# A change to a kernel

A Trainium2 kernel in raw Bass for eight cores. Each change is traced through the code before it is run; then its result is given, and at the end why.

## The inputs

From the reference program:

~~~python
D_MODEL = 2048
BATCH = 2
SEQ = 8192
DEPTH = 1
HEAD_DIM = 128
BLOCK = 128
EPS = 1e-6
DIL_PATTERNS = ((128, 1), (512, 4), (2048, 16))
N_GROUPS = len(DIL_PATTERNS)
A_HEADS_PER_GROUP = 8
A_HEADS = N_GROUPS * A_HEADS_PER_GROUP
A_WIDTH = A_HEADS * HEAD_DIM
A_OUT = A_HEADS_PER_GROUP * HEAD_DIM
B_Q_HEADS = 16
B_KV_HEADS = 2
B_GROUP = B_Q_HEADS // B_KV_HEADS
B_WINDOW = 128
B_Q_WIDTH = B_Q_HEADS * HEAD_DIM
B_KV_WIDTH = B_KV_HEADS * HEAD_DIM
D_FF = 4 * D_MODEL
N_ATTN_HEADS = B_Q_HEADS + A_HEADS
OFF_QA = 0
OFF_KA = OFF_QA + A_WIDTH
OFF_VA = OFF_KA + A_WIDTH
OFF_QB = OFF_VA + A_WIDTH
OFF_KB = OFF_QB + B_Q_WIDTH
OFF_VB = OFF_KB + B_KV_WIDTH
OFF_GA = OFF_VB + B_KV_WIDTH
OFF_GB = OFF_GA + D_MODEL
IN_COLS = OFF_GB + D_MODEL
kernel_name = "hybrid_dilated_swa_sink_gated_block"
def setup_inputs(seed: int = 0) -> dict:
    key = jax.random.key(seed)
    ks = jax.random.split(key, 15)
    f32 = jnp.float32
    def w(k, shape, fan_in):
        return jax.random.normal(k, shape, f32) * (fan_in ** -0.5)
    def gain(k, shape):
        return 1.0 + 0.1 * jax.random.normal(k, shape, f32)
    return {
        "x": jax.random.normal(ks[0], (BATCH, SEQ, D_MODEL), f32),
        "norm1_g": gain(ks[1], (DEPTH, D_MODEL)),
        "w_in": w(ks[2], (DEPTH, D_MODEL, IN_COLS), D_MODEL),
        "q_norm_a": gain(ks[3], (DEPTH, HEAD_DIM)),
        "k_norm_a": gain(ks[4], (DEPTH, HEAD_DIM)),
        "q_norm_b": gain(ks[5], (DEPTH, HEAD_DIM)),
        "k_norm_b": gain(ks[6], (DEPTH, HEAD_DIM)),
        "sinks_b": 0.5 * jax.random.normal(ks[7], (DEPTH, B_Q_HEADS), f32),
        "w_branch_a": w(ks[8], (DEPTH, A_OUT, D_MODEL), A_OUT),
        "w_branch_b": w(ks[9], (DEPTH, B_Q_WIDTH, D_MODEL), B_Q_WIDTH),
        "w_out": w(ks[10], (DEPTH, D_MODEL, D_MODEL), D_MODEL),
        "norm2_g": gain(ks[11], (DEPTH, D_MODEL)),
        "w_ff1": w(ks[12], (DEPTH, D_MODEL, D_FF), D_MODEL),
        "w_ff2": w(ks[13], (DEPTH, D_FF, D_MODEL), D_FF),
    }
~~~

## The kernel

This version passes the check below. Parts that the changes do not touch are left out, as marked.

~~~python
import math
from contextlib import ExitStack
from dataclasses import dataclass
import numpy as np
import ml_dtypes
import concourse.bass as bass
import concourse.mybir as mybir
from concourse.bass_utils import run_bass_kernel_spmd
F32 = mybir.dt.float32
BF16 = mybir.dt.bfloat16
AF = mybir.ActivationFunctionType
ALU = mybir.AluOpType
D = 2048
NCH = 16
TOWN = 2048
TEXT = 4096
DFF = 8192
EPS = 1e-6
NEG = -1.0e9
N_CORES = 8
OFF_QA, OFF_KA, OFF_VA, OFF_QB, OFF_KB, OFF_VB, OFF_GA, OFF_GB = 0, 3072, 6144, 9216, 11264, 11520, 11776, 13824
IN_COLS = 15872
class Grp:
    def __init__(self, name, d, halo, nheads):
        self.name, self.d, self.halo, self.nheads = name, d, halo, nheads
        self.start = TOWN - halo
        self.L = (halo + TOWN) // d
        self.Lq = TOWN // d
        self.nb = self.Lq // 128 + 1
        self.nblk = d * self.nb
        self.ktot = halo + TOWN
# ... lines 32 to 34 left out
GB = Grp("b", 1, 128, 2)
AGRPS = [GA0, GA1, GA2]
def alibi_slopes():
    i = np.arange(1, 41, dtype=np.float32)
    return (2.0 ** (-8.0 * i / 40)).astype(np.float32)
NPIECE = 84
KPIECE = 52
NV = {"a0": 8, "a1": 8, "a2": 8, "b": 2}
STEPS, NG, TAIL, LEAD = 160, 128, 16, 8
def gate_steps():
    weight = [4 if s % 20 in range(4, 12) else 3 for s in range(STEPS)]
    total, done, acc, out = sum(weight), 0, 0, []
    for x in weight:
        acc += x
        want = acc * (NG - TAIL - LEAD) // total
        out.append(want - done)
        done = want
    return out
class Area:
    def __init__(self, nc, base, limit):
        self.nc, self.base, self.limit, self.n = nc, base, limit, 0
    def at(self, name, shape, dtype, off):
        nbytes = int(np.prod(shape[1:])) * (4 if dtype == F32 else 2)
        assert off % 32 == 0 and self.base + off + nbytes <= self.limit, (name, off, nbytes)
        self.n += 1
        return self.nc.alloc_sbuf_tensor_at(f"{name}_{self.n}", list(shape), dtype, offset=self.base + off)
def ap_of(t):
    return t if isinstance(t, bass.AP) else t[:]
def custom_ap(base_ap, extra_off, dims):
    a = ap_of(base_ap)
    return bass.AP(a.tensor, a.offset + extra_off, [list(a.ap[0])] + [list(x) for x in dims])
class Q:
    def __init__(self, eng):
        self.eng, self.seen = eng, {}
    def wait_ge(self, sem, value):
        if self.seen.get(sem.name, 0) < value:
            self.seen[sem.name] = value
            self.eng.wait_ge(sem, value)
# ... lines 73 to 94 left out
    def __init__(self, n, limits):
        self.free, self.usable, self.limits = list(range(n)), set(range(n)), limits
        self.of, self.use, self.next = {}, {}, 0
        self.total = [0] * 16
# ... lines 99 to 112 left out
NOST = 6
class Plan:
    def __init__(self):
# ... lines 116 to 126 left out
        self.gz_stored = [[] for _ in range(32)]
        self.slot_done = {}
        self.slot_last = {}
        self.upto = KPIECE
# ... lines 131 to 133 left out
        self.v_stored = {}
        self.nk = 0
    def add(self, kind, **kw):
        it = Item(kind, **kw)
        self.order.append(it)
        return it
    def load(self, upto=KPIECE):
        for p in self.slots.fill(upto):
            s = self.slots.of[p]
            self.add("wload", i=p, stage=s, n=self.slots.use[p], mm=self.slot_done.get(s, ()))
    def release(self, pieces, mm):
        for p, ev in zip(pieces, mm):
            s = self.slots.of[p]
            self.slot_done[s] = ev
            self.slot_last[s] = len(self.order)
            if s in self.slots.usable:
                self.slots.free.append(s)
        self.load(self.upto)
    def main_bank(self):
        b = self.main % self.ring
        self.main += 1
        return b
    def flush(self):
        while self.pending:
            it = self.pending.pop(0)
            if it.kind == "ep":
                lo, cnt = self.sum_ring
                b = lo + self.nsum % cnt
                self.nsum += 1
                it.sum_bank, it.sum_free = b, self.bank_free[b]
                self.bank_free[b] = ("f_ln", it.n)
            self.order.append(it)
# ... lines 166 to 168 left out
        it = Item("val", n=self.nv, g=g, i=blk, pieces=pieces, ncols=ncols, col0=col0, bank=bank, t0=t0,
                  bank_free=self.bank_free[bank], stage=s, stage_use=self.stage_uses[s])
# ... lines 171 to 180 left out
    def proj(self, piece, t0, n, dst, **kw):
        self.nf += 1
        b = self.main_bank()
        it = Item("proj", n=self.nf, pieces=(piece,), t0=t0, ncols=n, bank=b, bank_free=self.bank_free[b],
                  job=dst, **kw)
        self.order.append(it)
        self.flush()
        self.add("proj2", job=it)
        self.bank_free[b] = ("f_out", self.nf)
        self.pending.append(Item("ep", n=self.nf, job=it))
# ... lines 191 to 195 left out
        it = Item("gate", n=self.ng, i=i // 4, j=i % 4, pieces=(piece,), bank=b, bank_free=self.bank_free[b],
                  stage=s, stage_use=self.z_uses[s])
# ... lines 198 to 208 left out
    def put_out(self, it, idx):
        s = self.no % NOST
        self.no += 1
        it.stage, it.stage_use, it.pieces = s, self.o_uses[s], (idx,)
        self.o_uses[s] += 1
        self.o_stored[idx].append((s, 16 * self.o_uses[s]))
    def add_pv(self, st):
        g, h, _, is_b, slot, _ = UNITS[st // 4]
        it = self.add("pv", i=st // 4, j=st % 4, n=st)
        if is_b:
            self.put_out(it, slot)
        return [(h, c) for c in range(4)] if g is GA2 and st % 4 == 3 else []
    def add_fin(self, h, c):
        self.put_out(self.add("fin", i=h, j=c), h)
    def build(self):
        self.norm_stage()
        self.key_stage()
        self.tail = Tail(self)
        self.attention_stage()
        self.tail.tail_slots(self)
    def norm_stage(self):
        self.load(4)
# ... lines 231 to 233 left out
        def va(sl, j):
            nonlocal vb
            self.values(GA2, j, tuple(4 * sl + i for i in range(4)), 512, 512 * sl, vb % 4)
            vb += 1
        def tr(j):
            for half in range(2):
                b = 4 + (2 * j + half) % 4
                self.add("tr", i=j, j=half, bank=b, bank_free=self.bank_free[b])
                self.bank_free[b] = ("x_tc1", j + 1) if half else ("x_tc0", j + 1)
# ... lines 243 to 257 left out
        for s, ev in ((8, ("x_norm", 32)), (9, ("x_norm", 32)), (10, ("x_tr", 64))):
            self.slot_done[s] = ev
        self.load()
        for j in range(28, 32):
# ... lines 262 to 264 left out
    def halo_head(self, g, h, piece):
        s = self.nk % 2
        self.nk += 1
        for t in range(0, g.halo, 512):
            self.proj(piece, g.start + t, min(512, g.halo), ("k", g, s, t), first=t == 0, stage_use=self.k_uses[s])
        self.k_uses[s] += 1
        self.k_stored[g.name, h] = (s, 16 * self.k_uses[s])
        self.pending.append(Item("kstore", n=self.nf, g=g, i=h, stage=s))
        self.release((piece,), [("f_mm", self.nf)])
# ... lines 274 to 296 left out
                    gk, h = heads.pop(0)
                    self.cols.append(("c", OFF_KA + (1024 if gk is GA1 else 0) + 128 * h, 0))
                    self.halo_head(gk, h, pc)
                    pc += 1
                if nblock % 5 == 3 and ncomb < 12:
                    self.add("tcomb", i=ncomb)
                    ncomb += 1
            self.v_stored[g.name] = list(self.stage_uses)
            self.release(pieces, [("v_mm", self.nv)] * len(pieces))
        self.values_done = ("v_mm", self.nv)
        for gk, h in heads:
            self.halo_head(gk, h, pc)
            self.cols.append(("c", OFF_KB + 128 * h, 0))
            pc += 1
        self.flush()
        self.halo_done = ("f_mm", self.nf)
        for x in range(4):
            self.add("tcomb", i=12 + x)
        assert ncomb == 12 and pc == KPIECE
        self.nf_halo = self.nf
    def attention_stage(self):
        nk = self.tail.nk
        f0 = self.nf_halo
        self.key_banks = list(self.bank_free)
        self.v_total, self.k_total = list(self.stage_uses), list(self.k_uses)
        for q in range(nk):
            self.add("kquad", i=q)
        for u in range(3):
            self.add("qload", i=u)
        for g in (GA0, GA1, GA2, GB):
            self.add("kload", g=g, i=0)
            self.add("vload", g=g, i=0)
        self.add("restore")
        self.add("esx")
        self.ring, self.z_slots = 4, 6
        self.bank_free = [("f_out", f0 + 4 * nk - 4)] * 3 + [("f_out", f0 + 4 * nk)] * 3 + [("f_ln", f0 + 4 * nk)] * 2
        self.attn_free = list(self.bank_free)
        old = self.slots
        self.slots = Slots(7, {})
        self.slots.of, self.slots.use, self.slots.next = old.of, old.use, KPIECE
        self.slots.free = [6, 0, 1, 2, 3, 4, 5]
        self.key_total = list(old.total)
        self.slots.total = [old.total[k] + self.tail.key_uses[k] if k < TSLOT else old.total[k] for k in range(16)]
        for s in range(6):
            self.slot_done[s] = ("prod", self.tail.prod[nk - 1, "P4"])
        self.upto = NPIECE
        self.load(NPIECE)
        def job(i):
            p = KPIECE + i // 4
            self.gate(i, p)
            if i % 4 == 3:
                self.release((p,), [("g_mm", self.ng)])
        per_step = gate_steps()
        ng = 0
        for i in range(LEAD):
            if i in (1, 2):
                self.add("kend", i=i - 1)
            elif i in (3, 4):
                self.add("prep", i=i - 3)
            job(i)
            ng += 1
        fin = []
        for st in range(STEPS):
            u, f = divmod(st, 4)
            self.add("scores", i=u, j=f, n=st)
            if st > 0:
                fin += self.add_pv(st - 1)
            if fin:
                self.add_fin(*fin.pop(0))
            if f == 1 and u >= 1:
                if u + 1 < NU:
                    self.add("prep", i=u + 1)
                g, h, _, is_b, _, bj = UNITS[u - 1]
                if u + 2 < NU:
                    self.add("qload", i=u + 2, n=u)
                if not is_b and h < 7:
                    self.add("kload", g=g, i=h + 1, n=u)
                    self.add("vload", g=g, i=h + 1, n=u)
                elif is_b and bj == 7:
                    self.add("kload", g=GB, i=1, n=u)
                    self.add("vload", g=GB, i=1, n=u)
            for _ in range(per_step[st]):
                job(ng)
                ng += 1
        self.add_pv(STEPS - 1)
        for h, c in fin:
            self.add_fin(h, c)
        self.add("oload")
        for i in range(ng, NG):
            if i == NG - 8:
                self.add("tload")
            if i == NG - 6:
                self.add("ocomb")
            if i == NG - 3:
                self.add("tsum")
            job(i)
        assert self.slots.next == NPIECE
TSLOT = 12
PAIRS = []
for i_ in range(4):
    for g_ in (GA2, GA0, GA1):
        PAIRS.append(("k", g_, (2 * i_, 2 * i_ + 1)))
PAIRS.append(("k", GB, (0, 1)))
for i_ in range(4):
    h_ = 2 * i_
    PAIRS += [("q", GA0, (5 * h_, 5 * h_ + 5)), ("q", GB, (5 * h_ + 3, 5 * h_ + 4)), ("q", GA1, (5 * h_ + 1, 5 * h_ + 6)),
              ("q", GB, (5 * h_ + 8, 5 * h_ + 9)), ("q", GA2, (5 * h_ + 2, 5 * h_ + 7))]
NKQ = 2 * len(PAIRS)
B11, B21, B22, T1, T2, T3, T4 = range(7)
PRODUCT = {"P1": (0, "A11", B11, True), "P2": (0, "A12", B21, False), "P6": (1, "S2", T2, True),
           "P7": (1, "A21", T3, False), "P4": (1, "A22", T4, False), "P5": (2, "S1", T1, True),
           "P3": (2, "S4", B22, False)}
BRANCH = {"a11": (6, "Wa0", 0), "a12": (7, "Wa0", 1), "a21": (6, "Wa1", 0), "a22": (7, "Wa1", 1)}
QUARTER = {"11": (0, 0), "12": (0, 1), "21": (1, 0), "22": (1, 1)}
@dataclass
class Quad:
    i: int
    p: int
    kind: str
    n: int
    s: int
    kd: int
    ke: int
    ku: int
    ka: int
    kc: int
    src: int
class Tail:
    def __init__(self, plan):
        self.quads = [Quad(i, i % 2, "K", i // 2, 0, 0, 0, 0, 0, 0, 0) for i in range(NKQ)]
        self.nk = NKQ
        nd = ne = nu = na = ncb = 0
        for p in range(2):
# ... lines 430 to 439 left out
        self.ws = [4 * (q.i // 2) if q.kind == "K" else 2 * NKQ + 4 * (q.i - NKQ) for q in self.quads]
        self.prod, nprod = {}, 0
        for q in self.quads:
            for i, name in self.products(q):
                if name[0] != "s":
                    nprod += 1
                    self.prod[i, name] = nprod
        self.slot, self.slot_use, self.slot_free = {}, {}, {}
        old = sorted(range(TSLOT // 2), key=lambda s: plan.slot_last[s])
        self.key_uses = self.assign(self.quads[:NKQ], [2 * s + x for s in old for x in range(2)])
        self.key_first = dict(plan.slot_done)
    def tail_slots(self, plan):
        old = sorted(range(TSLOT // 2), key=lambda s: plan.slot_last[s])
        self.assign(self.quads[NKQ:], [2 * s + x for s in old for x in range(2)])
    def assign(self, quads, first):
        freed = []
        for q in quads:
            for i, name in self.products(q):
                at = self.quads[i]
                if name in PRODUCT and (at.kind != "K" or at.p):
                    freed.append((i, PRODUCT[name][1], self.prod[i, name]))
                elif name in ("a12", "a22"):
                    freed.append((i, BRANCH[name][1], self.prod[i, name]))
        uses, n = [0] * TSLOT, 0
        for q in quads:
# ... lines 465 to 482 left out
    def blocks(self, q):
        return ["A21", "A22", "A11", "A12"] + (["Wa0", "Wa1"] if q.kind == "D" else [])
    def products(self, q):
        if q.kind == "K":
            names = [(q.i, "P1")]
            if q.i:
                names += [(q.i - 1, "P4"), (q.i - 1, "s22")]
# ... lines 490 to 492 left out
            return names + ([(q.i, "P4")] if q.i == NKQ - 1 else [])
        names = [(q.i, "P1")]
        if q.i > NKQ and self.quads[q.i - 1].kind != "D":
            names.append((q.i - 1, "P4"))
# ... lines 497 to 501 left out
def area_of(n):
    return (n + 6) % 8
SLOPES = alibi_slopes()
UNITS = []
# ... lines 506 to 510 left out
NU = len(UNITS)
def attn_blocks(g, f):
    if g.d == 1:
        return [(128 * (4 * f + j), 4 * f + j, 4 * f + j + 1, 4 * f + j, 4 * f + j + 1) for j in range(4)]
    if g.d == 4:
        return [(512 * f + 128 * j, 3 + 4 * f + j if j else f, 4 + 4 * f + j, 5 * f + j, 5 * f + j + 1)
                for j in range(4)]
    return [(128 * r, r, 16 + r, r, 16 + r) for r in range(4 * f, 4 * f + 4)]
def count_steps(kind_of):
    seen, out = {}, []
    for st in range(STEPS):
        k = kind_of(st)
        seen[k] = seen.get(k, 0) + 1
        out.append((k, seen[k]))
    return out
def step_kind(st):
    g = UNITS[st // 4][0]
    return "b" if g is GB else "a0" if g is GA0 else "a12"
STEP_N = count_steps(step_kind)
OUT_FREE = {"b": "o_b", "a0": "o_a0", "a12": "o_add"}
SUM_FREE = {"b": "r_ln", "a0": "d_copy", "a12": "d_add"}
def build_program():
    nc = bass.Bass("TRN2", target_bir_lowering=False, dynamic_dma_scratch_size=4096)
    def dram(name, shape, dt, kind):
        return nc.dram_tensor(name, list(shape), dt, kind=kind).ap()
# ... lines 536 to 563 left out
    order = plan.order
    tail = plan.tail
    quads = tail.quads
    psum = [nc.alloc_psum_tensor(f"bank{i}", [128, 512], F32) for i in range(8)]
    CB = 4224
# ... lines 569 to 575 left out
    g2 = carea.at("g2", [128, NCH], F32, 704)
    st = [carea.at(f"st{i}", [128, 4], F32, 768 + 32 * i) for i in range(3)]
    A = Area(nc, CB + 1216, 229344)
    W0, OWN, HAL = 0, 32768, 98304
    RX = HAL + 65536
    VST = RX + 32768
    G1 = VST + 4096
    RTAB = G1 + 8192
# ... lines 584 to 592 left out
    FREE = RTAB + 2560
# ... lines 594 to 601 left out
    KEYB = {"a0": 4352, "a1": 5120, "a2": 8192, "b": 4352}
# ... lines 603 to 611 left out
    PT = [A.at(f"PT{i}", [128, 1024], BF16, off + 16384 + 2048 * i) for i in range(2)]
# ... lines 613 to 615 left out
    PS = [A.at(f"PS{i}", [128, 512], BF16, (W0 + 31744, off + 20480)[i]) for i in range(2)]
# ... lines 617 to 624 left out
    U = A.at("U", [128, 7, 8, 512], BF16, OWN)
# ... lines 626 to 628 left out
    H = A.at("H", [128, 7, 8, 512], BF16, HAL)
    ACC = HAL + 57344
# ... lines 631 to 636 left out
    S = {}
    es = ExitStack()
    def sems(*names):
        for name in names:
            S[name] = es.enter_context(nc.semaphore(name))
# ... lines 642 to 648 left out
    sems("tcomb", "kc")
    sems("e_c", "e_p", "s_mm", "p_exp", "p_t", "p_s", "pv_mm", "ps_mm", "r_ln", "r_rec", "o_b", "o_a0", "d_copy",
         "o_add", "d_add", "n_ln", "n_rec", "o_fin")
    sems("prod", "wsum", "snap", "t16", "t15", "comb", "ocomb")
    sems("sig", "m_ga", "m_c", "m_gb", "m_add")
    sems("acc_t", "acc11", "acc22", "acc12", "acc21", "h2", "sqe", "sqacc", "hl_hi", "hl_lo", "n2_sum", "n2_ln", "n2_exp", "r2")
    sems("uc", "u_relu", "u_act", "u12", "vmul", "rmul")
    def after(e, ev):
        if ev:
            e.wait_ge(S[ev[0]], ev[1])
    def weight(p):
        return w[plan.slots.of[p]]
    def weight_in(e, p):
        e.wait_ge(S[f"w_in{plan.slots.of[p]}"], 16 * plan.slots.use[p])
    def hsl(c, t0, n):
        if t0 < TOWN:
            return hH[:, t0 // 512, c, t0 % 512:t0 % 512 + n]
        return hO[:, c, t0 - TOWN:t0 - TOWN + n]
    def normed(c, j):
        if j < 16:
            return hH[:, j // 4, c:c + 8, 128 * (j % 4):128 * (j % 4) + 128]
        return hO[:, c:c + 8, 128 * j - TOWN:128 * j - TOWN + 128]
    def perm(tile, d, L, u0, n):
        if d == 1:
            return tile[:, u0:u0 + n]
        return custom_ap(tile, u0 // d, [[1, n // d], [L, d]])
    def step_free(st, names, bank):
        if st == 0:
            return plan.attn_free[bank]
        kind, n = STEP_N[st - 1]
        return names[kind], n
    def head_slots(e, idx, stored, sem):
        for s, v in stored[idx]:
            e.wait_ge(S[f"{sem}{s}"], v)
    nquad = len(quads)
    def prod_done(e, i, name):
        e.wait_ge(S["prod"], tail.prod[i, name])
    def slot_ready(e, q, name):
        ev = tail.slot_free[q.i, name]
        k = tail.slot[q.i, name]
        if ev:
            e.wait_ge(S["prod"], ev[0])
            e.wait_ge(S["wsum"], ev[1])
        elif q.kind == "K":
            after(e, tail.key_first[k // 2])
            after(e, tail.key_first[k] if k in tail.key_first else None)
        else:
            after(e, plan.slot_done[k // 2])
            if k in plan.slot_done:
                after(e, plan.slot_done[k])
    def block_in(e, q, name):
        k = tail.slot[q.i, name]
        old = (plan.key_total if q.kind == "K" else plan.slots.total)[k]
        e.wait_ge(S[f"w_in{k}"], 16 * (old + tail.slot_use[q.i, name]))
    def wblock(q, name):
        return tw[tail.slot[q.i, name]]
    def weight_sum(e, eng, q, x):
        name, a, b, op = (("S1", "A21", "A22", ALU.add), ("S2", "S1", "A11", ALU.subtract),
                          ("A21", "A11", "A21", ALU.subtract), ("S4", "A12", "S2", ALU.subtract))[x]
        for src in (a, b):
            if src[0] == "A":
                block_in(e, q, src)
        e.wait_ge(S["wsum"], tail.ws[q.i] + x)
        if name[0] == "S":
            slot_ready(e, q, name)
        eng.tensor_tensor(out=wblock(q, name)[:], in0=wblock(q, a)[:], in1=wblock(q, b)[:], op=op).then_inc(S["wsum"], 1)
    def head_comb(e, eng, p, y):
        x, half = divmod(y, 2)
        if p:
            prod_done(e, quads[NKQ + 80 * p - 9].i, "P4")
        e.wait_ge(S["ocomb"], 8 * p + y)
        if x == 0:
# ... lines 721 to 735 left out
    NKF = F0 + 4 * NKQ
    def keys_done(e):
        prod_done(e, NKQ - 1, "P4")
        e.wait_ge(S["f_out"], NKF)
        for s in range(4):
            e.wait_ge(S[f"h_out{s}"], 16 * ((NKQ // 2 + 1 - s // 2) // 2))
    def operand(q, op, c):
        if q.kind != "K":
            return (U if q.kind in "EY" else H)[:, op, c, :]
        t = 512 * q.p
        if op in (T2, T3, T4):
            return kT[op][:, c, t:t + 512]
        t += 0 if op in (B11, B21) else 1024
        return hO[:, c + (8 if op in (B21, B22) else 0), t:t + 512]
# ... lines 750 to 764 left out
        by = quads[q.src + c]
# ... lines 766 to 773 left out
    def operand_free(e, q):
        if q.kind == "D" and q.p == 0:
            e.wait_ge(S["g_mm"], NG)
        else:
            prod_done(e, quads[q.i - q.n - 1].i, "P4")
    def nsqacc(q, x):
        return 30 * q.p + max(0, 4 * q.n + x + 1 - 2)
    def pe_program(eng):
# ... lines 782 to 799 left out
        def product(q, name):
# ... lines 801 to 803 left out
            else:
                e.wait_ge(S["wsum"], tail.ws[q.i] + {"S1": 1, "S2": 2, "A21": 3, "S4": 4}[wname])
            if first:
                bank_ready(q, r)
# ... lines 808 to 821 left out
            for c in range(8):
                operand_in(e, q, op, c)
                mm = eng.matmul(psum[3 * (q.i % 2) + r][:, :], lhsT=wblock(q, wname)[:, 128 * c:128 * c + 128],
                                rhs=operand(q, op, c), start=first and c == 0, stop=c == 7,
                                skip_group_check=not first)
            mm.then_inc(S["prod"], 1)
        def key_sum(q, x):
            m = 4 * q.i + ("11", "22", "12", "21").index(x)
            e.wait_ge(S["f_sq"], F0 + m + 1)
            if m < 2:
                after(e, plan.key_banks[6 + m])
                e.wait_ge(S["f_ln"], F0)
            else:
                e.wait_ge(S["f_ln"], F0 + m - 1)
            eng.matmul(psum[6 + m % 2][:, :], lhsT=ones[:], rhs=sq[m % 4][:], start=True,
                       stop=True).then_inc(S["f_sum"], 1)
        e.wait_ge(S["ones"], 1)
        for it in order:
# ... lines 840 to 851 left out
            elif k == "val":
                g, nk = it.g, NCH // len(it.pieces)
                if g is GA2:
                    e.wait_ge(S["x_tc0"], it.i + 1)
# ... lines 856 to 866 left out
                for c in range(NCH):
                    if c % nk == 0:
                        weight_in(e, it.pieces[c // nk])
                    wt = weight(it.pieces[c // nk])
                    mm = eng.matmul(psum[it.bank][:, 0:it.ncols], lhsT=lhs[c],
                                    rhs=wt[:, c % nk * it.ncols:(c % nk + 1) * it.ncols], start=c == 0,
                                    stop=c == NCH - 1)
                mm.then_inc(S["v_mm"], 1)
# ... lines 875 to 886 left out
            elif k == "kquad":
                for i, name in tail.products(quads[it.i]):
                    if name[0] == "s":
                        key_sum(quads[i], name[1:])
# ... lines 891 to 914 left out
            elif k == "scores":
# ... lines 916 to 920 left out
                for role in range(2):
# ... lines 922 to 925 left out
                    for j, x in enumerate(ent):
                        kb = x[1 + role]
                        mm = eng.matmul(psum[4 + role][:, 128 * j:128 * j + 128],
                                        lhsT=Kt[g.name][:, 128 * kb:128 * kb + 128], rhs=Qt[u % 3][:, x[0]:x[0] + 128],
                                        start=True, stop=True)
                    mm.then_inc(S["s_mm"], 1)
            elif k == "pv":
                u, f = it.i, it.j
# ... lines 934 to 947 left out
        def branch(q, name):
# ... lines 949 to 959 left out
            for c in range(8):
                mm = eng.matmul(psum[b][:, :], lhsT=wblock(q, wname)[:, 128 * c:128 * c + 128],
                                rhs=oA[q.p][:, t, c, :], start=c == 0, stop=c == 7)
            mm.then_inc(S["prod"], 1)
        for q in quads[NKQ:]:
            for i, name in tail.products(q):
                if name in BRANCH:
                    branch(quads[i], name)
# ... lines 968 to 976 left out
    def act_program(eng):
        e = Q(eng)
        nb_b = 0
        def key_square(q, x):
            m = 4 * q.i + ("11", "22", "12", "21").index(x)
            if x == "11":
                prod_done(e, q.i, "P2")
                src = psum[3 * (q.i % 2)][:, :]
            else:
                e.wait_ge(S["kc"], 3 * q.i + {"22": 1, "12": 2, "21": 3}[x])
                src = {"22": k15, "12": k16[q.i % 2], "21": ks1[q.i % 2]}[x][:]
            e.wait_ge(S["f_sum"], F0 + m - 3 if m >= 4 else F0)
            e.wait_ge(S["x_norm"], 32)
            eng.activation(out=sq[m % 4][:], in_=src, func=AF.Square).then_inc(S["f_sq"], 1)
        def key_factor(q, x):
            m = 4 * q.i + ("11", "22", "12", "21").index(x)
            r = rb[m % 4]
            e.wait_ge(S["f_sum"], F0 + m + 1)
            e.wait_ge(S["f_out"], F0 + m - 3 if m >= 4 else F0)
            eng.activation(out=r[:], in_=psum[6 + m % 2][:, :], func=AF.Ln, bias=128.0 * EPS).then_inc(S["f_ln"], 1)
            e.wait_ge(S["f_ln"], F0 + m + 1)
            eng.activation(out=r[:], in_=r[:], func=AF.Exp, scale=-0.5).then_inc(S["f_rb"], 1)
        def key_quad(q):
            if q.i >= 2:
                e.wait_ge(S["f_out"], F0 + 4 * (q.i - 2) + 4)
            prod_done(e, q.i, "P1")
            e.wait_ge(S["x_norm"], 32)
            eng.copy(out=ks1[q.i % 2][:], in_=psum[3 * (q.i % 2)][:, :]).then_inc(S["snap"], 1)
# ... lines 1005 to 1014 left out
        for it in order:
# ... lines 1016 to 1026 left out
            elif k == "norm":
# ... lines 1028 to 1034 left out
                eng.activation(out=xs[s][:], in_=xt[t][:], func=AF.Square,
                               accum_out=st[t][:, 0:1]).then_inc(S["x_sq"], 1)
                e.wait_ge(S["x_sq"], j + 1)
                eng.activation(out=st[t][:, 1:2], in_=st[t][:, 0:1], func=AF.Ln, scale=1.0 / D,
                               bias=EPS).then_inc(S["x_ln"], 1)
                e.wait_ge(S["x_ln"], j + 1)
                eng.activation(out=st[t][:, 2:3], in_=st[t][:, 1:2], func=AF.Exp,
                               scale=-0.5).then_inc(S["x_rstd"], 1)
            elif k == "tr" and it.j == 0:
# ... lines 1044 to 1096 left out
            elif k == "scores":
                for role in range(2):
                    e.wait_ge(S["s_mm"], 2 * n + role + 1)
                    if n >= 2:
                        e.wait_ge(S["p_t"], 2 * (n - 2) + role + 1)
# ... lines 1102 to 1150 left out
        def sigmoids(kd):
            p, n = divmod(kd, 8)
            e.wait_ge(S[f"gt_in{kd % 2}"], 32 * (kd // 2 + 1))
            for j in range(2):
                g = gt[p][kd % 2][:, j, :, :]
                eng.activation(out=g, in_=g, func=AF.Sigmoid).then_inc(S["sig"], 1)
# ... lines 1157 to 1208 left out
        def norm_factors(p):
            for t in range(2):
                r = r2b[:, 512 * t:512 * t + 512]
                e.wait_ge(S["n2_sum"], 2 * p + t + 1)
                eng.activation(out=r, in_=psum[6 + t][:, :], func=AF.Ln, scale=1.0 / D, bias=EPS).then_inc(S["n2_ln"], 1)
            for t in range(2):
                r = r2b[:, 512 * t:512 * t + 512]
                e.wait_ge(S["n2_ln"], 4 * p + t + 1)
                eng.activation(out=r, in_=r, func=AF.Exp).then_inc(S["n2_exp"], 1)
        def inverse_factors(p):
            e.wait_ge(S["vmul"], 32 * p + 32)
            e.wait_ge(S["n2_exp"], 2 * p + 2)
            eng.activation(out=r2b[:], in_=r2b[:], func=AF.Ln).then_inc(S["n2_ln"], 2)
            e.wait_ge(S["n2_ln"], 4 * p + 4)
            eng.activation(out=r2b[:], in_=r2b[:], func=AF.Exp, scale=-1.0).then_inc(S["r2"], 1)
# ... lines 1224 to 1249 left out
    def gate_stage_free(e, job):
        e.wait_ge(S[f"z_out{job.stage}"], 16 * job.stage_use)
        if job.stage_use == 0 and job.stage < 2:
            for s in (2 * job.stage, 2 * job.stage + 1):
                e.wait_ge(S[f"v_out{s}"], 16 * plan.v_total[s])
        elif job.stage_use == 0:
            e.wait_ge(S["f_sum"], NKF)
            e.wait_ge(S["f_out"], NKF)
    def dve_program(eng):
# ... lines 1259 to 1283 left out
        def key_bank(q, r):
            return psum[3 * (q.i % 2) + r][:, :]
        def key_c21(q):
            prod_done(e, q.i, "P4")
            e.wait_ge(S["snap"], q.i + 1)
            e.wait_ge(S["t15"], q.i + 1)
            eng.tensor_tensor(out=ks1[q.i % 2][:], in0=key_bank(q, 1), in1=ks1[q.i % 2][:],
                              op=ALU.add).then_inc(S["kc"], 1)
# ... lines 1292 to 1317 left out
        def key_quad(q):
# ... lines 1319 to 1324 left out
            e.wait_ge(S["snap"], q.i + 1)
            prod_done(e, q.i, "P6")
            if q.i >= 2:
                e.wait_ge(S["f_out"], F0 + 4 * (q.i - 2) + 3)
            eng.tensor_tensor(out=k16[q.i % 2][:], in0=key_bank(q, 1), in1=ks1[q.i % 2][:],
                              op=ALU.add).then_inc(S["t16"], 1)
            if o:
                key_out(o, "22")
                e.wait_ge(S["f_out"], F0 + 4 * o.i + 2)
            prod_done(e, q.i, "P5")
            eng.tensor_tensor(out=k15[:], in0=key_bank(q, 2), in1=ks1[q.i % 2][:], op=ALU.add).then_inc(S["t15"], 1)
            if o:
                key_out(o, "12")
                key_out(o, "21")
            prod_done(e, q.i, "P7")
            e.wait_ge(S["t15"], q.i + 1)
            eng.tensor_tensor(out=k15[:], in0=key_bank(q, 1), in1=k15[:], op=ALU.add).then_inc(S["kc"], 1)
# ... lines 1342 to 1344 left out
            key_out(q, "11")
            prod_done(e, q.i, "P3")
            e.wait_ge(S["t16"], q.i + 1)
            eng.tensor_tensor(out=k16[q.i % 2][:], in0=key_bank(q, 2), in1=k16[q.i % 2][:],
                              op=ALU.add).then_inc(S["kc"], 1)
        eng.memset(ones[:], 1.0).then_inc(S["ones"], 1)
        for it in order:
# ... lines 1352 to 1364 left out
            elif k == "norm":
                j = it.i
                e.wait_ge(S["x_rstd"], j + 1)
                e.wait_ge(S["c_g1"], 16)
                eng.scalar_tensor_tensor(out=xs[j % 2][:], in0=xt[j % 3][:], scalar=st[j % 3][:, 2:3], in1=g1b[:],
                                         op0=ALU.mult, op1=ALU.mult).then_inc(S["x_norm"], 1)
            elif k == "tr" and it.j == 1:
# ... lines 1372 to 1405 left out
            elif k == "scores":
# ... lines 1407 to 1431 left out
                else:
                    after(e, plan.slot_done[7])
                    keys_done(e)
                eng.tensor_tensor(out=PS[p][:], in0=PT[p][:, 0:512], in1=PT[p][:, 512:1024],
# ... lines 1436 to 1485 left out
        def bank(q, r):
            return psum[3 * (q.i % 2) + r][:, :]
        def kept_sums(q, x):
            e.wait_ge(S["snap"], q.i + 1)
            prod_done(e, q.i, "P6" if x == "t16" else "P5")
            if q.i == NKQ:
                if x == "t16":
# ... lines 1493 to 1539 left out
        def next_sum(q, x):
            if q.i + 1 < nquad:
                weight_sum(e, eng, quads[q.i + 1], x)
        def merge_quad(q):
            p, kd = q.p, q.kd
            g = gt[p][kd % 2]
            def gate(j, x):
                o, t = QUARTER[x]
                return g[:, j, o, 512 * t:512 * t + 512]
            def branch_a(x):
                b, _, _ = BRANCH["a" + x]
                prod_done(e, q.i, "a" + x)
                e.wait_ge(S["sig"], 2 * kd + 2)
                eng.tensor_tensor(out=gate(0, x), in0=psum[b][:, :], in1=gate(0, x), op=ALU.mult).then_inc(S["m_ga"], 1)
            def gate_b(x, src):
                e.wait_ge(S["sig"], 2 * kd + 2)
                eng.tensor_tensor(out=gate(1, x), in0=src, in1=gate(1, x), op=ALU.mult).then_inc(S["m_gb"], 1)
            def merged(x, dst):
                eng.tensor_tensor(out=dst, in0=gate(0, x), in1=gate(1, x), op=ALU.add).then_inc(S["m_add"], 1)
# ... lines 1559 to 1566 left out
            next_sum(q, 0)
            prod_done(e, q.i, "P7")
            e.wait_ge(S["t15"], q.i + 1)
            eng.tensor_tensor(out=t15[:], in0=bank(q, 1), in1=t15[:], op=ALU.add).then_inc(S["m_c"], 1)
# ... lines 1571 to 1573 left out
            next_sum(q, 2)
            prod_done(e, q.i, "P2")
            gate_b("11", bank(q, 0))
            e.wait_ge(S["m_ga"], 4 * kd + 1)
# ... lines 1578 to 1583 left out
            merged("22", U[:, B22, q.n, :])
            prod_done(e, q.i, "P3")
            e.wait_ge(S["t16"], q.i + 1)
            eng.tensor_tensor(out=t16[:], in0=bank(q, 2), in1=t16[:], op=ALU.add).then_inc(S["m_c"], 1)
# ... lines 1588 to 1593 left out
            combine(q, 2)
            prod_done(e, q.i, "P4")
            eng.tensor_tensor(out=s1[q.i % 2][:], in0=bank(q, 1), in1=s1[q.i % 2][:], op=ALU.add).then_inc(S["m_c"], 1)
            e.wait_ge(S["m_c"], 3 * kd + 3)
# ... lines 1598 to 1601 left out
        def acc_of(q, x):
            o, t = QUARTER[x]
            return acc[area_of(q.n)][:, o, 512 * t:512 * t + 512]
        def acc_ready(q):
            if q.kind == "E":
                e.wait_ge(S[f"xr_in{area_of(q.n)}"], 16 * (q.p + 1))
            elif q.s == 0:
                e.wait_ge(S["vmul"], 32 * q.p + 4 * q.n + 4)
            else:
                e.wait_ge(S["acc21"], q.ka - 7)
        def acc_kept(q, x):
            t, done = {"22": (t15, "t15"), "12": (t16, "t16"), "21": (s1[q.i % 2], "t16")}[x]
            acc_ready(q)
            e.wait_ge(S[done], q.i + 1)
            if q.kind == "Y" and q.s:
                e.wait_ge(S["acc" + x], q.ka - 7)
            a = acc_of(q, x)
            eng.tensor_tensor(out=a, in0=a, in1=t[:], op=ALU.add).then_inc(S["acc_t"], 1)
        def acc_sum(q, x):
            name, r, kept = {"11": ("P2", 0, 0), "22": ("P7", 1, 1), "12": ("P3", 2, 2), "21": ("P4", 1, 3)}[x]
            prod_done(e, q.i, name)
            e.wait_ge(S["acc_t"], 3 * q.ka + kept)
            a = acc_of(q, x)
            eng.tensor_tensor(out=a, in0=bank(q, r), in1=a, op=ALU.add).then_inc(S["acc" + x], 1)
        def scale_up(p, m):
            n, x = divmod(m, 4)
            o, t = divmod(x, 2)
            a = acc[area_of(n)][:, o, 512 * t:512 * t + 512]
            e.wait_ge(S["n2_exp"], 2 * p + 2)
            e.wait_ge(S["h2"], 32 * p + 32)
            e.wait_ge(S["sqe"], 32 * p + 32)
            eng.tensor_tensor(out=a, in0=a, in1=r2b[:, 512 * t:512 * t + 512], op=ALU.mult).then_inc(S["vmul"], 1)
        def scale_down(q, x):
            o, t = QUARTER[x]
            a = acc[area_of(q.n)][:, o, 512 * t:512 * t + 512]
            if q.kind != "Y" or q.s < 3:
                return
            e.wait_ge(S["acc" + x], q.ka + 1)
            e.wait_ge(S["r2"], q.p + 1)
            eng.tensor_tensor(out=a, in0=a, in1=r2b[:, 512 * t:512 * t + 512], op=ALU.mult).then_inc(S["rmul"], 1)
        def up21(q):
            prod_done(e, q.i, "P4")
            e.wait_ge(S["snap"], q.i + 1)
            eng.tensor_tensor(out=s1[q.i % 2][:], in0=bank(q, 1), in1=s1[q.i % 2][:], op=ALU.add).then_inc(S["uc"], 1)
        def split_squares(p):
            for t in range(2):
                sq_ = r2b[:, 512 * t:512 * t + 512]
                hi, lo = hl[t]
                e.wait_ge(S["sqacc"], 30 * p + 30)
                prod_done(e, quads[NKQ + 80 * p + 15].i, "P4")
                eng.tensor_copy(out=hi, in_=sq_).then_inc(S["hl_hi"], 1)
                e.wait_ge(S["hl_hi"], 2 * p + t + 1)
                eng.tensor_tensor(out=lo, in0=sq_, in1=hi, op=ALU.subtract).then_inc(S["hl_lo"], 1)
        for q in quads[NKQ:]:
# ... lines 1656 to 1682 left out
            if q.kind == "U":
                prod_done(e, q.i, "P7")
                e.wait_ge(S["t15"], q.i + 1)
                eng.tensor_tensor(out=t15[:], in0=bank(q, 1), in1=t15[:], op=ALU.add).then_inc(S["uc"], 1)
                next_sum(q, 3)
                prod_done(e, q.i, "P3")
                e.wait_ge(S["t16"], q.i + 1)
                eng.tensor_tensor(out=t16[:], in0=bank(q, 2), in1=t16[:], op=ALU.add).then_inc(S["uc"], 1)
# ... lines 1691 to 1723 left out
    def out_stage_free(e, it):
        e.wait_ge(S[f"o_out{it.stage}"], 16 * it.stage_use)
        if it.stage_use == 0:
            e.wait_ge(S["f_out"], NKF)
            after(e, plan.slot_done[7])
    def sp_program(eng):
        e = Q(eng)
        nb_b = nfin = 0
        def xload(j):
            if j >= 3:
                e.wait_ge(S["x_norm"], j - 2)
            eng.dma_start(out=xt[j % 3][:], in_=xe[128 * j:128 * j + 128, :]).then_inc(S[f"x_in{j % 3}"], 16)
        def pair_stored(kind, g, x):
            for n, (kd, gg, heads) in enumerate(PAIRS):
                if kd == kind and gg is g and x in heads:
                    e.wait_ge(S[f"h_out{2 * (n % 2) + heads.index(x)}"], 16 * (n // 2 + 1))
        def store_pair(n):
            kind, g, heads = PAIRS[n]
            for o, x in enumerate(heads):
                e.wait_ge(S["f_out"], F0 + 4 * (2 * n + 1) + 3 + o)
                dst = ks[g.name][x, :, g.halo:g.ktot] if kind == "k" else qs[x]
                eng.dma_start(out=dst, in_=hst[2 * (n % 2) + o][:]).then_inc(S[f"h_out{2 * (n % 2) + o}"], 16)
        eng.dma_start(out=ident[:], in_=ident_in[:, :]).then_inc(S["c_id"], 16)
        for it in order:
# ... lines 1748 to 1756 left out
            elif k == "restore":
                prod_done(e, NKQ - 1, "P5")
                e.wait_ge(S["hx_out"], 16)
                eng.dma_start(out=hO[:, 0:8, 1024:2048], in_=hx[:, :, :]).then_inc(S["hx_in"], 16)
            elif k == "qload":
                u = it.i
                pair_stored("q", UNITS[u][0], u)
                if n:
                    e.wait_ge(S["s_mm"], 8 * n)
                else:
                    for s in range(2):
# ... lines 1768 to 1795 left out
            elif k == "kload":
# ... lines 1797 to 1799 left out
                if n:
                    e.wait_ge(S["s_mm"], 8 * n)
                else:
                    prod_done(e, NKQ - 1, "P4")
                eng.dma_start(out=Kt[it.g.name][:, :], in_=ks[it.g.name][it.i]).then_inc(S["kin_" + it.g.name], 16)
            elif k == "vload":
# ... lines 1806 to 1809 left out
                else:
                    prod_done(e, NKQ - 1, "P4")
                sem = S["vin_" + it.g.name]
                if it.g is GA2:
# ... lines 1814 to 1826 left out
        def heads_in(p):
            for op, g, t in ((B11, 1, 0), (T3, 1, 1), (B22, 2, 1), (B21, 2, 0)):
                k = 4 if op == T3 else 1 + op
                eng.dma_start(out=H[:, op, :, :], in_=oTd[2 * p + t, g]).then_inc(S[f"o_in{k}"], 16)
        def branch_heads_in(p):
            for t in range(2):
                eng.dma_start(out=oA[p][:, t, :, :], in_=oTd[2 * p + t, 0]).then_inc(S["o_in0"], 16)
        def gates_in(kd):
            p, n = divmod(kd, 8)
            for j in range(2):
                eng.dma_start(out=gt[p][kd % 2][:, j, :, :],
                              in_=gz[16 * j + n:16 * j + n + 9:8, :, 1024 * p:1024 * p + 1024].rearrange(
                                  "h p t -> p h t")).then_inc(S[f"gt_in{kd % 2}"], 16)
        def residual_in(p, n):
            eng.dma_start(out=acc[area_of(n)][:, :, :],
                          in_=xT_in[n:n + 9:8, :, 1024 * p:1024 * p + 1024].rearrange("h p t -> p h t")
                          ).then_inc(S[f"xr_in{area_of(n)}"], 16)
        def store(p, n, o, t, count):
            eng.dma_start(out=out[n + 8 * o, :, 1024 * p + 512 * t:1024 * p + 512 * (t + count)],
                          in_=acc[area_of(n)][:, o, 512 * t:512 * (t + count)]).then_inc(S[f"y_out{area_of(n)}"], 16)
        e.wait_ge(S["s_mm"], 2 * STEPS)
        e.wait_ge(S["p_t"], 2 * STEPS)
        e.wait_ge(S["pv_mm"], STEPS)
# ... lines 1850 to 1857 left out
        for p in range(2):
# ... lines 1859 to 1873 left out
            for n in (0, 1) if p else (2, 3):
                prod_done(e, d7.i, "a22")
                residual_in(p, n)
            for n in (2, 3) if p else (4, 5):
# ... lines 1878 to 1886 left out
            else:
                prod_done(e, quads[NKQ + 71].i, "P4")
                heads_in(1)
            for n in range(8):
# ... lines 1891 to 1910 left out
    def out_store(eng, it):
        eng.dma_start(out=oTd[it.j, it.pieces[0] // 8, :, it.pieces[0] % 8, :], in_=ost[it.stage][:]
                      ).then_inc(S[f"o_out{it.stage}"], 16)
    def pool_program(eng):
        e = Q(eng)
        def wload(p, s, freed):
            after(e, freed)
            eng.dma_start(out=w[s][:], in_=w_in[p]).then_inc(S[f"w_in{s}"], 16)
        def block_load(q, name):
            slot_ready(e, q, name)
            if q.kind == "D" and name[0] == "W":
                src = wdc[q.n, 4 + int(name[2])]
            else:
                x = ("A21", "A22", "A11", "A12").index(name)
                src = {"D": wdc, "E": wec, "U": w_ff1, "Y": w_ff2}[q.kind][8 * q.s + q.n, x]
                if q.kind == "Y" and q.s == 3:
                    src = wyc[q.n, x]
            if q.kind in "DE":
                e.wait_ge(S["wcache"], 16 * 56)
            eng.dma_start(out=wblock(q, name)[:], in_=src).then_inc(S[f"w_in{tail.slot[q.i, name]}"], 16)
        def key_block(q, name):
            slot_ready(e, q, name)
            x = ("A21", "A22", "A11", "A12").index(name)
            eng.dma_start(out=wblock(q, name)[:], in_=w_kq[q.n, x]).then_inc(S[f"w_in{tail.slot[q.i, name]}"], 16)
        def cache(i):
            if i < 16:
                dst, src = wdc[i // 2, 2 * (i % 2):2 * (i % 2) + 2], w_bb[i // 2, 2 * (i % 2):2 * (i % 2) + 2]
            elif i < 24:
                dst, src = wdc[i - 16, 4:6], w_ba[i - 16]
            elif i >= 40:
                n, x = divmod(i - 40, 2)
                dst, src = wyc[n, 2 * x:2 * x + 2], w_ff2[24 + n, 2 * x:2 * x + 2]
            else:
                n, x = divmod(i - 24, 2)
                dst, src = wec[n, 2 * x:2 * x + 2], w_out[n, 2 * x:2 * x + 2]
            eng.dma_start(out=dst, in_=src).then_inc(S["wcache"], 16)
        def add_squares(q, x):
            y = ("11", "22", "12", "21").index(x)
            if q.n == 0 and y < 2:
                return
            m = nsqacc(q, y)
            t = QUARTER[x][1]
            dst = r2b[:, 512 * t:512 * t + 512]
            e.wait_ge(S["sqe"], 4 * q.ke + y + 1)
            e.wait_ge(S["sqacc"], m - 1)
            eng.tensor_tensor(out=dst, in0=dst, in1=rt[m % 2][:], op=ALU.add).then_inc(S["sqacc"], 1)
        for it in order:
            if it.kind == "wload":
                if it.i == 4:
                    e.wait_ge(S["x_in2"], 16)
                wload(it.i, it.stage, it.mm)
            elif it.kind == "kquad":
                q = quads[it.i]
                if it.i == 0:
                    for name in tail.blocks(q):
                        key_block(q, name)
                if it.i % 2 == 0 and it.i + 2 < NKQ:
                    for name in tail.blocks(q):
                        key_block(quads[it.i + 2], name)
                if it.i >= NKQ - 56:
                    prod_done(e, it.i, "P1")
                    cache(it.i - NKQ + 56)
            elif it.kind == "tload":
                for name in tail.blocks(quads[NKQ]):
                    block_load(quads[NKQ], name)
            elif it.kind == "gate2":
                job = it.job
                e.wait_ge(S["g_dve" if job.stage % 2 else "g_act"], job.evict_n)
                eng.dma_start(out=gz[job.i, :, 512 * job.j:512 * job.j + 512], in_=zst[job.stage][:]
                              ).then_inc(S[f"z_out{job.stage}"], 16)
        for name in tail.blocks(quads[NKQ + 1]):
            block_load(quads[NKQ + 1], name)
        for q in quads[NKQ:]:
            prev = quads[q.i - 1]
            if q.i and prev.kind == "E":
                add_squares(prev, "12")
                add_squares(prev, "21")
            for name in tail.blocks(quads[q.i + 2]) if q.i + 2 < nquad else []:
                block_load(quads[q.i + 2], name)
            if q.kind == "E":
                for x in ("11", "22"):
                    add_squares(q, x)
    with nc.Block() as block:
        @block.sync
        def _(e):
            sp_program(e)
        @block.gpsimd
        def _(e):
            pool_program(e)
        @block.scalar
        def _(e):
            act_program(e)
        @block.vector
        def _(e):
            dve_program(e)
        @block.tensor
        def _(e):
            pe_program(e)
    return nc
def piece_columns():
    plan = Plan()
    plan.build()
    return plan.cols + [("c", OFF_GA + 128 * i, 0) for i in range(32)]
def pair_columns():
    out = []
    for kind, g, heads in PAIRS:
        if kind == "k":
            out.append([(OFF_KB if g is GB else OFF_KA + 1024 * AGRPS.index(g)) + 128 * h for h in heads])
        else:
            out.append([OFF_QB + 128 * UNITS[u][5] if g is GB else OFF_QA + 1024 * UNITS[u][5] + 128 * UNITS[u][1]
                        for u in heads])
    return out
def tile_w_kq(w):
    out = np.empty((NKQ // 2, 4, 128, 1024), np.float32)
    for n, cols in enumerate(pair_columns()):
        for x, (o, k) in enumerate(((1, 0), (1, 1), (0, 0), (0, 1))):
            out[n, x] = w[1024 * k:1024 * k + 1024, cols[o]:cols[o] + 128].reshape(8, 128, 128).transpose(
                1, 0, 2).reshape(128, 1024)
    return out
def tile_w_in(w):
    out = np.empty((NPIECE, 128, 2048), np.float32)
    for i, (kind, c0, c) in enumerate(piece_columns()):
        if kind == "c":
            out[i] = w[:, c0:c0 + 128].reshape(16, 128, 128).transpose(1, 0, 2).reshape(128, 2048)
        else:
            nk, ncol = (4, 512) if kind == "v" else (8, 256)
            out[i] = w[128 * nk * c:128 * nk * (c + 1), c0:c0 + ncol].reshape(nk, 128, ncol).transpose(
                1, 0, 2).reshape(128, 2048)
    return out
def quad_blocks(w, nq):
    t = w.reshape(2, 8, 128, 2, nq, 128).transpose(4, 3, 0, 2, 1, 5).reshape(nq, 2, 2, 128, 1024)
    return np.ascontiguousarray(np.stack([t[:, 1, 0], t[:, 1, 1], t[:, 0, 0], t[:, 0, 1]], axis=1))
def make_rtab(has_prev):
    kk = np.arange(128)[:, None].astype(np.float64)
    qq = np.arange(128)[None, :].astype(np.float64)
    cur = np.where(qq >= kk, -(qq - kk), NEG)
    prev_a = np.where(qq <= kk, -(128 + qq - kk), NEG)
    prev_b = np.where(qq < kk, -(128 + qq - kk), NEG)
    neg = np.full((128, 128), NEG)
    ha = prev_a if has_prev else neg
    hb = prev_b if has_prev else neg
    return np.ascontiguousarray(np.stack([cur, prev_a, prev_b, ha, hb], axis=1).astype(np.float32))
# ... lines 2053 to 2082 left out
_CACHE = {}
def kernel(**inputs):
    if "nc" not in _CACHE:
        _CACHE["nc"] = build_program()
    nc = _CACHE["nc"]
    maps = make_in_maps(**inputs)
    res = run_bass_kernel_spmd(nc, maps, core_ids=list(range(N_CORES)))
    outp = np.zeros((2, 4 * TOWN, D), np.float32)
    for c in range(N_CORES):
        b, s = divmod(c, 4)
        outp[b, s * TOWN:(s + 1) * TOWN] = res.results[c]["out"].reshape(D, TOWN).T
    return outp
~~~

## The check

Each version is built for the chip and then run in the instruction-level simulator with its race detector on. The run must end, and the outputs must be finite and agree with the reference within bounds. A version can fail by a data race, a semaphore race, a deadlock, NaN or inf, wrong values, a read of memory that it has not written, or a refusal by the build. The simulator fills memory that was never written with NaN and refuses most reads of bytes that still belong to an earlier tile.

## Change 1, to the kernel above

~~~diff
--- before.py
+++ after.py
@@ -339,6 +339,7 @@
         self.slots.total = [old.total[k] + self.tail.key_uses[k] if k < TSLOT else old.total[k] for k in range(16)]
         for s in range(6):
             self.slot_done[s] = ("prod", self.tail.prod[nk - 1, "P4"])
+        self.slot_done[6] = ("prod", self.tail.prod[nk - 1, "P1"])
         self.upto = NPIECE
         self.load(NPIECE)
         def job(i):
@@ -378,6 +379,8 @@
             for _ in range(per_step[st]):
                 job(ng)
                 ng += 1
+            if st % 5 < 2 and st < 140:
+                self.add("cache", i=2 * (st // 5) + st % 5, n=st)
         self.add_pv(STEPS - 1)
         for h, c in fin:
             self.add_fin(h, c)
@@ -1967,9 +1970,9 @@
                 if it.i % 2 == 0 and it.i + 2 < NKQ:
                     for name in tail.blocks(q):
                         key_block(quads[it.i + 2], name)
-                if it.i >= NKQ - 56:
-                    prod_done(e, it.i, "P1")
-                    cache(it.i - NKQ + 56)
+            elif it.kind == "cache":
+                e.wait_ge(S["s_mm"], 2 * it.n + 2)
+                cache(it.i)
             elif it.kind == "tload":
                 for name in tail.blocks(quads[NKQ]):
                     block_load(quads[NKQ], name)
~~~

### Trace

1. Hunks in order.
- `attention_stage`: `slot_done[6]` becomes `("prod", prod[nk-1,"P1"])` before `load(NPIECE)`. It touches the `wload` of slot 6, `w[6]` and semaphore `w_in6`.
- Step loop: adds `cache` items with `i=2*(st//5)+st%5` and `n=st`.
- `pool_program`: removes `prod_done(e, it.i, "P1")` and `cache(...)` from `kquad`. A `cache` branch waits on `s_mm` and copies DRAM to DRAM into `wdc`, `wec` and `wyc`, raising `wcache`.

2. Are all 56 copies issued exactly once? `st % 5 < 2 and st < 140` gives 28 groups of two. st=0,1 give i=0,1; st=70,71 give 28,29; st=135,136 give 54,55. `cache(i)` handles 0..15, 16..23, 24..39 and 40..55. The sum is 56*16=896, which equals `e.wait_ge(S["wcache"], 16 * 56)`. Only that total is waited on, so no partial count can mislead a reader.

3. Do readers of the cached DRAM still follow the copies? `tload` is appended after the step loop, at `i == NG - 8`, and its `block_load(quads[NKQ], ...)` has kind D and waits for 896. The Pool reaches it after the last `cache` item. The kind-Y loads from `wyc` carry no wait of their own, but the Pool has already waited for the full 896 earlier in its stream. The Trainium skill's DMA page says a full completion count means the data has landed, so these reads are ordered. Sources are weights that the printed code never writes.

4. Can the Pool's new wait block something that PE needs to reach scores `n`? At st=0 the wait is `s_mm >= 2`; at st=70, 142; at st=136, 274. Each `scores` item makes two increments, so step n completes 2n+2. In the order list, the step's `scores` precedes its `cache`. PE needs gates and weights from earlier items before that score; their `wload` items also lie earlier in the Pool's stream. Q and K loads are on SP. P and score evacuation are on ACT and DVE. Gate stores can be needed only by a later reuse of the stage; the body of `gate` is left out, but `gate2` names an already created job. `wload` items produced by step n are before its `cache`, and those after it serve later gates. No cycle appears.

5. What did the removed `P1` waits protect? PAIRS has 12+1+20=33 entries, so NKQ=66 and the waits began at kquad 10. Kquads 0..9 already ran without them. Each `key_block` calls `slot_ready`, which waits on `prod` and `wsum` of the previous occupant, or on `key_first` for a first use. So loads for quad 12, issued at kquad 10, still wait for their own slots. The body of `assign` is left out, but the same events guard unpaced reuse in the first ten quads.

6. Which later Pool access relied on the last wait, P1 of quad 65? `slots.free = [6, 0, 1, ...]` makes slot 6 the first `wload`. Slot numbers below TSLOT share `w_in{k}` with half-slots of the key blocks, so `w_in6` was raised by key blocks just before. An unguarded early load could mix those counts. Now `mm=self.slot_done.get(s, ())` carries the prod event and `wload` executes `after(e, freed)`. The wait has the same semaphore and the same value as the removed one, at the same point before this DMA. Slots 0..5 still carry P4 of quad 65.

7. Does replacing the old slot 6 event drop an order? Printed releases use PE events `f_mm` or `v_mm`, preceding the key products on PE. The tensor-engine page states that matmuls complete in program order, so P1 implies them.

8. Does the overwritten entry alter another wait? `key_first = dict(plan.slot_done)` was copied when Tail was built, before the assignment. Later gate releases replace entry 6 before the tail uses it. `slot_last` indices shift with the extra items, but `sorted` uses only their order, which stays unchanged.

9. Can the new kind disturb another engine? Visible chains test `k ==` names; left-out branches cannot be read. DRAM-to-DRAM copies touch no SBUF tile or PSUM bank. `s_mm` is only raised, with a monotone wait, and step 160 stays beyond the last cache.

10. Riskiest is the `w[6]` load on the shared `w_in6`; it closes at `after(e, freed)` with the new `slot_done[6]`. No fault was found, and the forecast is a pass, with residual doubt in the unseen `assign` and `gate` lines.

Verdict before the run: it passes the check (chance of passing: 88 in 100).

### Result

The version passed the check. It also gave the right result on a Trainium2 chip.

## Why change 1 passed

A near version failed with a semaphore race:

~~~text
SemaphoreRace: Pool (I-1746) increments semaphore 115:w_in6 from 240 to 256 and is not ordered after DVE (I-12496)'s wait for it >= 240, which can be met by Pool (I-1730) (incremented it to 240) and also by this update: on hardware the wait may pass after either.
~~~

From that version to this one:

~~~diff
--- before.py
+++ after.py
@@ -340,4 +340,5 @@
         for s in range(6):
             self.slot_done[s] = ("prod", self.tail.prod[nk - 1, "P4"])
+        self.slot_done[6] = ("prod", self.tail.prod[nk - 1, "P1"])
         self.upto = NPIECE
         self.load(NPIECE)
~~~

Slot 6 is where this could break. Key blocks and gate pieces raise one semaphore: `key_block` and `wload` both increment `w_in6`. The bytes are apart: half-slot 6 maps to slot `k // 2` = 3, so the near fault concerns counts, not `w[6]`.

The passing kernel ordered the slot 6 load by `prod_done(e, it.i, "P1")`, whose last trip was quad 65. The change removes it, and `self.slot_done[6] = ("prod", self.tail.prod[nk - 1, "P1"])` puts the same count into `after(e, freed)`.

Without that line, the message shows Pool (I-1746) taking `w_in6` from 240 to 256 with no order after DVE (I-12496)'s wait for 240, set by Pool (I-1730). Likely these are the slot 6 `wload`, a `block_in` of `weight_sum`, and a late key block.

P1 suffices because blocks and sums belong to quad pairs (`4 * (q.i // 2)`). P3 of quad 64 waits for the pair's fourth sum, which follows every `block_in` of `weight_sum`. P1 of quad 65 likely comes later on PE; the rest of `products` is left out. The rule, that an increment must be ordered after a wait that it could meet but that does not count it, or after the increments that the wait counted, fits the message.

The trace in hindsight. The forecast was right. Step 6 decided it: it named the shared `w_in6`, the first load and `after(e, freed)`. It did not name the DVE wait to be protected, nor show why P1 of quad 65 follows it.

Step 7 is false in "Printed releases use PE events `f_mm` or `v_mm`": `job` also prints a release with `("g_mm", self.ng)`. That release comes after the new line, so the step's conclusion stands. Step 9 is false in "step 160": with `STEPS` 160 the steps run 0 to 159, and the last cache is at step 136.

Recounted and right: 56 copies, 896, NKQ 66, waits 2, 142 and 274.

Steps 4, 5 and 9 leaned on left-out lines of `gate`, `assign` and the engine chains. The result settles those doubts for this version.

To carry over. When a change moves work and its wait off a queue, check each later DMA there that raises a semaphore shared with earlier loads: some event must still order it after every engine's wait for the previous count, or after the increments that the wait counted.
